# A change to a kernel

A Trainium2 kernel in raw Bass. Each change is traced through the code before it is run; then its result is given, and at the end why.

## The inputs

From the reference program:

~~~python
D_MODEL = 1024
BATCH = 1
SEQ = 512
DEPTH = 2
MLA_HEADS = 4
MLA_Q_LORA = 256
MLA_KV_LORA = 128
MLA_D_NOPE = 128
MLA_D_ROPE = 64
MLA_D_V = 128
ROPE_THETA = 10000.0
DIFF_HEADS = 4
DIFF_D_QK = 64
DIFF_D_V = 2 * DIFF_D_QK
SSD_HEADS = 16
SSD_HEAD_DIM = 64
SSD_D_INNER = SSD_HEADS * SSD_HEAD_DIM
SSD_GROUPS = 4
SSD_STATE = 128
SSD_CONV = 4
SSD_CHUNK = 128
SSD_CONV_DIM = SSD_D_INNER + 2 * SSD_GROUPS * SSD_STATE
D_MIX = MLA_HEADS * MLA_D_V + DIFF_HEADS * DIFF_D_V + SSD_D_INNER
IN_SIZES = (MLA_Q_LORA, MLA_KV_LORA, MLA_D_ROPE,
            DIFF_HEADS * 2 * DIFF_D_QK, DIFF_HEADS * 2 * DIFF_D_QK, DIFF_HEADS * DIFF_D_V,
            SSD_D_INNER, SSD_CONV_DIM, SSD_HEADS)
N_IN = sum(IN_SIZES)
MOE_GROUPS = 4
MOE_EXPERTS_PER_GROUP = 8
N_EXPERTS = MOE_GROUPS * MOE_EXPERTS_PER_GROUP
MOE_TOP_K = 2
D_EXPERT = 512
MOE_BLOCK = 128
Q_BLOCK = 128
NORM_EPS = 1e-6
SUBLN_EPS = 1e-5
kernel_name = 'hybrid_mla_diff_ssd_hmoe'
~~~

The reference program's inputs, by name, type and shape:

~~~text
x: float32 [1, 512, 1024]
c: float32 [1, 1024]
positions: int32 [1, 512]
w_ada: float32 [2, 1024, 6144]
b_ada: float32 [2, 6144]
norm1_w: float32 [2, 1024]
w_in: float32 [2, 1024, 5072]
mla_q_norm_w: float32 [2, 256]
mla_w_uq: float32 [2, 256, 768]
mla_kv_norm_w: float32 [2, 128]
mla_w_ukv: float32 [2, 128, 1024]
diff_lambda: float32 [2, 4, 64]
diff_subln_w: float32 [2, 128]
ssd_conv_w: float32 [2, 4, 2048]
ssd_conv_b: float32 [2, 2048]
ssd_dt_bias: float32 [2, 16]
ssd_a_log: float32 [2, 16]
ssd_d: float32 [2, 16]
ssd_norm_w: float32 [2, 1024]
w_out: float32 [2, 2048, 1024]
norm2_w: float32 [2, 1024]
router_w_group: float32 [2, 1024, 4]
router_b_group: float32 [2, 4]
router_w_expert: float32 [2, 1024, 32]
router_b_expert: float32 [2, 32]
exp_w_gate: float32 [2, 32, 1024, 512]
exp_w_up: float32 [2, 32, 1024, 512]
exp_w_down: float32 [2, 32, 512, 1024]
final_norm_w: float32 [1024]
~~~

## The kernel

This version passes the check below. Parts that the changes do not touch are left out, as marked.

~~~python
import math
from contextlib import ExitStack
import numpy as np
import concourse.bass as bass
from concourse import mybir
F32 = mybir.dt.float32
F32R = mybir.dt.float32r
BF16 = mybir.dt.bfloat16
I32 = mybir.dt.int32
U32 = mybir.dt.uint32
ALU = mybir.AluOpType
ACT = mybir.ActivationFunctionType
AX = mybir.AxisListType.X
P = 128
T, D, L = 512, 1024, 2
TT, KT = T // P, D // P
NH = 4
# ... lines 18 to 21 left out
NG, NE_G = 4, 8
NE = NG * NE_G
# ... lines 24 to 29 left out
DIFF_SCALE = DQK ** -0.5
# ... lines 31 to 36 left out
CH = 512
CHE = KT * CH
C_ID, C_U, C_SU, C_ONE, C_CM = 0, 128, 256, 384, 512
C_D4, C_D32, C_E32, C_K8, C_INV, C_PH, C_HALF, C_SEL = 1024, 1028, 1060, 1092, 1100, 1101, 1102, 1103
C_PART = 1104
C_GRP, C_HEAD, C_SUM = 1106, 1122, 1126
C_N = 1142
B_DTB, B_ALOG, B_D, B_RB, B_LAM, B_LI = 0, 16, 32, 48, 84, 340
B_N = 343
R_CW, R_CB, R_QN, R_KN, R_SUB, R_NW1, R_BADA, R_NW2, R_N = 0, 64, 80, 82, 83, 84, 92, 108, 116
R_LANES, R_CYC, R_SETS, R_THR, R_FORCE, R_KROW, R_KCOL, R_EROW, R_ECOL, R_HALF, R_PERM = \
    0, 192, 236, 332, 380, 383, 415, 416, 417, 418, 419
R_ALL = 547
def routing_constants():
    i = np.arange(P)
    r = np.zeros((P, R_ALL), np.float32)
# ... lines 53 to 61 left out
    first = -np.arange(NE, dtype=np.float32)
# ... lines 63 to 127 left out
CHUNKS = [("I", j) for j in range(10)] + ["U"] + [("A", j) for j in range(4, 12)] \
# ... lines 129 to 139 left out
def hybrid_kernel(nc, x, c, positions, w_ada, b_ada, norm1_w, w_in, mla_q_norm_w, mla_w_uq, mla_kv_norm_w, mla_w_ukv,
# ... lines 141 to 144 left out
    with ExitStack() as ctx:
        at = {}
        def sb(name, shape, dt=F32):
            at[name] = (nc.sbuf_base + 31) // 32 * 32
            return ctx.enter_context(nc.sbuf_tensor(name, shape, dt))
        def sem(name):
            s = ctx.enter_context(nc.semaphore(name))
            layer_sems.append(s)
            return s
# ... lines 154 to 158 left out
        X = sb("x_sb", [P, TT, D])
        HT = sb("ht", [P, KT, T])
        MOD = sb("mod", [P, 6, D])
        YA = sb("ya", [P, 2, NH, T])
        F = sb("f_area", [P, 6144])
        TRIG = sb("trig", [P, T])
        CON = sb("con", [P, C_N])
        IDB = sb("ident_bf", [P, P], BF16)
        CMB = sb("causal_bf", [P, P], BF16)
        GSEL = sb("group_sel", [P, 16], F32R)
        BC = sb("bc", [P, B_N])
        COLS = sb("cols", [P, R_N])
        MCOL = sb("mod_cols", [P, 2 * KT])
        COND = sb("cond", [P, KT])
        SM = sb("small", [P, 832])
        WR = sb("w_router", [P, KT, NG + NE])
        PAY = sb("pay", [P, TT, 2, 4], F32R)
        TBI = sb("tables", [P, 5, V_MAX], I32)
        EBC = sb("small_experts", [1, 2, V_MAX], I32)
        EID = sb("eid", [1, 48], I32)
        GIDX = [sb(f"gidx{s}", [P, 1], U32) for s in range(2)]
        SIDX = sb("sidx", [P, 2], U32)
        WIDX = [sb(f"widx{k}", [P, 1], U32) for k in range(2)]
        WROW0 = sb("first_rows", [P, 1], U32)
# ... lines 183 to 187 left out
        def fa(at, *shape):
            n = int(np.prod(shape))
            v = F[:, at:at + n]
            return v if len(shape) == 1 else v.rearrange("p (a b) -> p a b", a=shape[0])
        XS, Z, BTOK, BT, CT = ov(0, TT, DI), ov(4096, TT, DI), ov(8192, TT, T), ov(10240, SG, T), ov(12288, SG, T)
        CV = [ov(14336, T), ov(14848, T)]
        SX = [ov(15360, T), ov(15872, T)]
# ... lines 195 to 203 left out
        YT1, YT2, JSS = fa(4096, 512), fa(4608, 512), fa(5120, 256)
        DTG, WDT = fa(4096, T), fa(5248, KT, 2 * SH)
        ROT = fa(3072, T)
        DIST = fa(0, TT, T)
        SQB, RSB = fa(2048, T), fa(2560, T)
        CS = [fa(3584 + 512 * m, T) for m in range(3)]
        POSR = fa(5632, T)
        ADS = [MOD[:, 2 + j // 2, (j % 2) * CH:(j % 2 + 1) * CH] for j in range(4)]
        ADA_SLOT, ADA_BANK = (2, 3, 5, 4), (0, 1, 5, 6)
# ... lines 213 to 221 stand in the diff
            return ("ring", j * CHE) if j < 2 else ("ov", (j - 2) * CHE)
        W_L = [rounded(f"w_low{j}", *at_slot(j), CHE) for j in range(6)]
        W_H = [rounded(f"w_high{k}", "f_area", 2048 * k, 2048) for k in range(2)]
        yaf = YA[:, :, :, :].rearrange("p a h t -> p (a h t)")
        htf = HT[:, :, :].rearrange("p k t -> p (k t)")
        HN_H, HN_L = rounded("hn_high", "ya", 0, KT, T), rounded("hn_low", "mod", 2 * D, KT, T)
# ... lines 228 to 233 left out
        XTA = MOD[:, 3].rearrange("p (k t) -> p k t", k=KT)
        HTA = MOD[:, 1, 512:1024].rearrange("p (k t) -> p k t", k=4)
        XGB, YBB, HB = F[0:64, 4096:5120], fa(5632, 512), MOD[0:64, 0, 0:512]
        XTB = fa(5120, KT, 64)
# ... lines 238 to 244 left out
        ID, UU, SU, ONE = (CON[:, a:a + P] for a in (C_ID, C_U, C_SU, C_ONE))
# ... lines 246 to 251 left out
        SS, MS, RS = sm(0, TT), sm(4, TT), sm(8, TT)
        DTT, ADT, ACS, NACS, EACS, DEND, ETOT, STMP = (sm(16 + 64 * k, TT, SH) for k in range(8))
# ... lines 254 to 268 left out
        GCOL, SCOL = sm(712, KT), sm(720, KT)
# ... lines 270 to 279 left out
        def routing(at, n, rows=P):
            return rtf[0:rows, at:at + n]
        BANKS = ctx.enter_context(nc.psum_tensor("banks", [P, 8, 512], F32))
        PS = [BANKS[:, b, :] for b in range(8)]
# ... lines 284 to 289 left out
        s_late = sem("s_late")
# ... lines 291 to 346 left out
        s_xr = sem("s_xr")
        s_res = sem("s_res")
# ... lines 349 to 355 stand in the diff
        s_ntf = sem("s_ntf")
        s_lg = sem("s_lg")
        s_ge = sem("s_ge")
        s_gf = sem("s_gf")
        s_oh = sem("s_oh")
        s_pp = sem("s_pp")
# ... lines 362 to 374 left out
        s_xta = sem("s_xta")
        s_xbt = sem("s_xbt")
        s_xtb = sem("s_xtb")
# ... lines 378 to 397 left out
        s_gd = [kept_sem("s_gd0"), kept_sem("s_gd1")]
# ... lines 399 to 417 left out
        s_fout = kept_sem("s_fout")
        s_fw = kept_sem("s_fw")
        s_fst = kept_sem("s_fst")
        s_tick = kept_sem("s_tick")
        block = ctx.enter_context(nc.Block())
        N_PAR, N_PAR2 = 16 * 8, 16 * 10
        def acc_bank(name):
            n = ACC[name]
            return PS[n % 2], s_accf[n % 2], n // 2 + 1
        def tr_bank(name):
            n = TRN[name]
# ... lines 429 to 448 left out
            tile = (("X", 4 * j + 3) if j < 4 else
                    (("DQ", "DK", "DV")[j - 6], 3) if j < 9 else ("C", 3))
            return s_acc, ACC[tile] + 1
        def tiles4(bank):
            return bank[:, :].rearrange("p (k j) -> p k j", k=4)
# ... lines 454 to 465 left out
        def every_nth(v, n, k):
            return v.rearrange("p (d k) -> p k d", k=n)[:, k, :]
# ... lines 468 to 471 left out
        def _(sp):
# ... lines 473 to 476 left out
            sp.dma_start(SM[:, 304:816].bitcast(I32), positions.partition_broadcast(P)).then_inc(s_con, 16)
            sp.dma_start(X[:, :, :], x.rearrange("a (t p) d -> p (a t) d", p=P)).then_inc(s_x0, 16)
            def load_ada(layer, j):
                sp.dma_start(SLOT[ADA_SLOT[j]].rearrange("p (k n) -> p k n", k=KT),
                             w_ada[layer, :, j * CH:(j + 1) * CH].rearrange("a (k p) n -> p (a k) n", p=P)).then_inc(s_ada[j], 16)
            def load_rows(layer):
                for first, n, src in ((R_NW2, 8, norm2_w[layer]), (R_NW1, 8, norm1_w[layer]), (R_BADA, 16, b_ada[layer, 0:2 * D]),
                                      (R_CB, 16, ssd_conv_b[layer]), (R_QN, 2, mla_q_norm_w[layer]), (R_KN, 1, mla_kv_norm_w[layer]),
                                      (R_SUB, 1, diff_subln_w[layer])):
                    sp.dma_start(ROWS[first:first + n, :], src.rearrange("a (m p) -> (a m) p", p=P)).then_inc(s_par, 16)
                sp.dma_start(ROWS[R_CW:R_CW + 64, :], ssd_conv_w[layer].rearrange("a k (m p) -> (a k m) p", p=P)).then_inc(s_par, 16)
            for j in range(4):
# ... lines 489 to 492 left out
            with sp.Fori(0, L) as l:
                def rows(w, o, n):
                    return w[bass.ds(l, 1), :, o:o + n].rearrange("a (k p) n -> p (a k) n", p=P)
                def load_chunk(n):
# ... lines 497 to 500 left out
                    if name[0] == "A":
                        sp.dma_start(tiles, rows(w_ada, name[1] * CH, CH)).then_inc(landed, 16)
                    elif name == ("I", 9):
                        for a, b, o in ((0, 448, 0), (448, 480, 416), (480, 512, 384)):
                            sp.dma_start(tiles[:, :, a:b], rows(w_in, o, b - a)).then_inc(landed, 16)
                    elif name[0] == "I":
                        sp.dma_start(tiles, rows(w_in, IN_COLS[name[1]], CH)).then_inc(landed, 16)
                    elif name == "U":
                        uq = dst[:, 0:2048].rearrange("p (k h n) -> p k h n", k=2, h=NH)
                        for k in range(2):
                            src = mla_w_uq[bass.ds(l, 1), k * P:(k + 1) * P, :].rearrange("a p (h n) -> (a p) h n", h=NH)
                            for a, b, o in ((0, 192, 0), (192, 224, 160), (224, 256, 128)):
                                sp.dma_start(uq[:, k, :, a:b], src[:, :, o:o + b - a]).then_inc(landed, 16)
                        sp.dma_start(dst[:, 2048:3072],
                                     mla_w_ukv[bass.ds(l, 1)].rearrange("a p n -> (a p) n")).then_inc(landed, 16)
                    else:
                        j = name[1]
                        sp.dma_start(dst.rearrange("p (f n) -> p f n", f=4),
                                     w_out[bass.ds(l, 1), OUT_ROWS[j] * 512:(OUT_ROWS[j] + 1) * 512, :]
# ... lines 520 to 527 stand in the diff
                assert 16 * len(small) == N_PAR2
                load_chunk(0)
                load_chunk(1)
                for dst, src in small:
                    sp.dma_start(dst, src).then_inc(s_par2, 16)
                def load_bias(a, b):
                    sp.dma_start(MOD[:, a:b, :].rearrange("p a n -> p (a n)"),
                                 b_ada[bass.ds(l, 1), a * D:b * D].partition_broadcast(P)).then_inc(s_bada, 16)
                sp.dma_start(POSR.bitcast(I32), positions.partition_broadcast(P)).then_inc(s_pos, 16)
                for n in range(2, 4):
                    load_chunk(n)
                sp.dma_start(SNW, ssd_norm_w[bass.ds(l, 1)].partition_broadcast(P)).then_inc(s_late, 16)
                for n in range(4, NCH):
# ... lines 541 to 555 stand in the diff
                sp.dma_start(routing(0, R_ALL), k_route).then_inc(s_route, 16)
                store_normed(1)
                for m in range(4):
# ... lines 559 to 574 left out
                def no_more(s, loaded):
                    for m in (s, 2 + s, 4 + s):
                        sp.wait_ge(s_small[m], loaded * 16 + 16)
                        sp.sem_inc(s_small[m], 16 * V_MAX)
# ... lines 579 to 592 left out
                sp.dma_start(MOD[:, 0], final_norm_w.rearrange("(a d) -> a d", a=1).partition_broadcast(P)).then_inc(s_fw, 16)
                load_rows(bass.ds(following, 1))
                sp.wait_ge(s_fw, l * 16 + 16)
                sp.wait_ge(s_par, l * N_PAR + 2 * N_PAR)
                sp.sem_inc(s_end, 1)
                sp.wait_ge(s_end, l * 5 + 5)
                sp.sem_inc(s_tick, 1)
# ... lines 600 to 604 left out
                sp.sem_inc(s_clr, 1)
            for t in range(TT):
                sp.wait_ge(s_fout, t + 1)
                sp.dma_start(out[0, t * P:(t + 1) * P, :], X[:, t, :]).then_inc(s_fst, 16)
# ... lines 609 to 612 left out
        def _(pool):
# ... lines 614 to 617 left out
            def rstd(dst, src, n, done):
                pool.tensor_tensor(dst, src, half.broadcast_to([P, n]), ALU.pow).then_inc(done, 1)
# ... lines 620 to 622 left out
            with pool.Fori(0, L) as l:
# ... lines 624 to 626 left out
                def load_large(k, rows):
                    pool.indirect_dma_start(SLOT[2 + k], None, matrix_rows[k], bass.IndirectOffsetOnAxis(ap=rows, axis=0),
                                            bounds_check=L * NE * P - 1, oob_is_err=False).then_inc(s_wa[k], 16)
                pool.wait_ge(s_first, 1)
                pool.wait_ge(s_ya, 2 * NH)
                for k in range(3):
                    load_large(k, WROW0[:, 0:1])
# ... lines 634 to 649 stand in the diff
                pool.wait_ge(s_ta, 1)
                gather(0, TBI[:, 0, 0:1].bitcast(U32))
                pool.wait_ge(s_tb, 1)
# ... lines 653 to 656 left out
                def after(q, value):
                    pool.wait_ge(q, value)
                    pool.sem_inc(s_tick, 1)
                def next_column(dst, c, i, k):
                    n = dst.shape[0]
                    pool.tensor_copy(dst, TBI[0:n, c, bass.ds(i + 1, 1)].bitcast(U32)).then_inc(s_pch, 1)
                    after(s_pch, i * 4 + (2 + k))
                def cycle(i, ahead):
# ... lines 665 to 687 left out
                    if ahead:
                        pool.tensor_copy(SIDX[:, :], TBI[:, 2:4, bass.ds(i + 1, 1)].rearrange("p a b -> p (a b)").bitcast(U32)).then_inc(s_slot, 1)
# ... lines 690 to 694 left out
                pool.sem_inc(s_all, 1)
# ... lines 696 to 701 left out
                pool.sem_inc(s_end, 1)
                after(s_clr, l + 1)
        @block.scalar
        def _(act):
            act.wait_ge(s_pro, 1)
            act.activation(COND[:, :], PS[2][:, 0:KT], ACT.Silu).then_inc(s_proa, 1)
            def quarters_ahead(before):
                for j in range(4):
                    act.wait_ge(s_adq, before + (j + 1))
                    act.activation(ADS[j], PS[ADA_BANK[j]][:, :], ACT.Copy).then_inc(s_adc, 1)
            def scaled_ahead(before):
                act.wait_ge(s_rsx, before + 3)
                act.activation(HR[2], X[:, 2, :], ACT.Copy, scale=RS[:, 2:3]).then_inc(s_hr, 1)
            act.wait_ge(s_x0, 16)
            for t in range(TT):
                if t:
                    act.wait_ge(s_ssx, t)
                act.activation(JUNK1, X[:, t, :], ACT.Square, accum_out=SS[:, t:t + 1]).then_inc(s_ssx, 1)
# ... lines 720 to 723 left out
            with act.Fori(0, L) as l:
                chain = [0]
                def link(ins):
                    chain[0] += 1
                    ins.then_inc(s_ach, 1)
                    act.wait_ge(s_ach, chain[0])
# ... lines 730 to 735 left out
                for t in range(TT):
                    for q in range(2):
                        bank, free, _ = tr_ready(("H", t, q))
                        act.activation(HT[:, 4 * q:4 * q + 4, t * P:(t + 1) * P], tiles4(bank), ACT.Copy).then_inc(free, 1)
                def quarters(j):
# ... lines 741 to 743 left out
                    act.activation(APS[j % 2], bank[:, :], ACT.Copy).then_inc(free, 1)
                    act.wait_ge(free, k)
                    act.sem_inc(s_mrow, 1)
                bank, free, _ = tr_ready("P")
                act.activation(COLS[:, :], bank[:, 0:R_N], ACT.Copy).then_inc(free, 1)
                def in_high(u):
# ... lines 750 to 752 left out
                    if 2 <= u < X_UNITS:
                        act.wait_ge(s_acc, ACC[("X", 2 * u - 3)] + 1)
# ... lines 755 to 758 left out
                    act.activation(in_place(u), in_half(SLOT[in_slot(u)], u), ACT.Copy).then_inc(s_inh, 1)
                act.wait_ge(s_adm, l + 1)
                act.sem_inc(s_tick, 1)
                in_high(0)
                for k in range(KT):
                    act.wait_ge(s_hm, k + 1)
                    act.activation(HN_H[:, k, :], HT[:, k, :], ACT.Copy).then_inc(s_hnh, 1)
                in_high(1)
                for m in range(16):
                    if 1 <= m <= 12:
                        bank, free, _ = tr_ready(("T", m - 1))
                        dst = XS[:, :, (m - 1) * P:m * P] if m <= 8 else BTOK[:, :, (m - 9) * P:(m - 8) * P]
                        act.activation(dst, bank[:, :].rearrange("p (t n) -> p t n", t=TT), ACT.Copy).then_inc(free, 1)
# ... lines 772 to 777 left out
                act.activation(DTG, bank[:, :], ACT.Copy).then_inc(free, 1)
# ... lines 779 to 797 left out
                def squares(cc, hf):
# ... lines 799 to 802 left out
                    act.sem_inc(s_ssg, 1)
                def fill_out(k):
                    name, m = SSD_FILL[k]
                    bank, free, _ = acc_ready((name, m))
                    act.activation({"DQ": DQT, "DK": DKT, "DV": DVT}[name][:, m, :], bank[:, :], ACT.Copy,
                                   scale=DIFF_SCALE if name == "DQ" else 1.0).then_inc(free, 1)
                for cc in range(TT):
                    for g in range(SG):
# ... lines 811 to 814 left out
                        for h in range(4):
                            ins = act.activation(MT[g % 2][:, h, :], bank[:, h * P:(h + 1) * P], ACT.Exp,
                                                 bias=NACS[:, cc, 4 * g + h:4 * g + h + 1])
                        ins.then_inc(free, 1)
                        act.wait_ge(free, k)
                        act.sem_inc(s_mx, 1)
# ... lines 821 to 840 left out
                def turned(k):
# ... lines 842 to 845 left out
                    act.activation(PT[:, 0:i + 1, i * P:(i + 1) * P],
                                   PS[6][:, 0:(i + 1) * P].rearrange("p (j q) -> p j q", j=i + 1), ACT.Copy).then_inc(s_pt, 1)
                def rms_rows(name, n, eps, dst, done):
                    bank, free, k = acc_ready(name)
                    act.activation(dst, bank[:, :], ACT.Ln, scale=1.0 / n, bias=eps).then_inc(free, 1)
                    act.wait_ge(free, k)
                    act.activation(dst, dst, ACT.Exp, scale=-0.5).then_inc(done, 1)
                def filled(name):
# ... lines 854 to 862 left out
                    elif kind == "C" and m < 3:
                        bank, free, _ = acc_ready(name)
                        act.activation(CS[m], bank[:, :], ACT.Square).then_inc(s_csq, 1)
                        act.activation(CQT[:, m, :] if m < 2 else CKVT, bank[:, :], ACT.Copy).then_inc(free, 1)
                    elif kind == "Y":
                        bank, free, _ = acc_ready(name)
                        act.activation(HT[:, 4 * (m % 2):4 * (m % 2) + 4, m // 2 * P:(m // 2 + 1) * P], tiles4(bank), ACT.Copy).then_inc(free, 1)
                    elif kind in ("QN", "KN", "V"):
                        bank, free, _ = acc_ready(name)
                        dst = {"QN": QN, "KN": KN, "V": VT}[kind]
                        act.activation(dst[:, m, :], bank[:, :], ACT.Copy, scale=MLA_SCALE if kind == "QN" else 1.0).then_inc(free, 1)
                def inputs_high(j):
# ... lines 875 to 877 left out
                    act.activation(Y_H[j % 2][:, :, :], Y[j], ACT.Copy).then_inc(s_yh, 1)
                def out_high(v):
# ... lines 880 to 884 left out
                    act.activation(OUT_H[v % 2][:, :, :], out_half(SLOT[n % 2], v), ACT.Copy).then_inc(s_wh, 1)
# ... lines 886 to 914 left out
                def feature_major2(t):
                    act.wait_ge(s_nt, t + 1)
                    for q in ((1,) if t == 3 else (0, 1)):
                        ins = act.activation(H2T[:, 4 * q:4 * q + 4, t * P:(t + 1) * P],
                                             PS[2 * t + q][:, :].rearrange("p (k t) -> p k t", k=4), ACT.Copy)
# ... lines 920 to 928 stand in the diff
                    act.sem_inc(s_ss2, 1)
                    if t == 2:
# ... lines 931 to 936 left out
                act.activation(flat(GE), flat(GE), ACT.Exp).then_inc(s_gf, 1)
                act.wait_ge(s_ge, 2)
# ... lines 939 to 951 stand in the diff
                    act.activation(HB, PS[5][64:128, :], ACT.Silu).then_inc(s_gsb, 1)
                    act.wait_ge(s_htb, i + 1)
                    act.activation(HTB[:, :, :], PS[6][:, 0:256].rearrange("p (k t) -> p k t", k=4), ACT.Copy).then_inc(s_htbe, 1)
# ... lines 955 to 962 left out
                for t in range(TT):
                    act.wait_ge(s_res, t + 1)
                    act.wait_ge(s_ssx, l * TT + (TT + t))
                    act.activation(JUNK1, X[:, t, :], ACT.Square, accum_out=SS[:, t:t + 1]).then_inc(s_ssx, 1)
                scaled_ahead(l * TT + TT)
                act.sem_inc(s_end, 1)
                act.wait_ge(s_clr, l + 1)
                act.sem_inc(s_tick, 1)
        @block.vector
        def _(dve):
# ... lines 973 to 998 left out
            dve.sem_inc(s_prod, 1)
            def mean_ahead(t, before):
                dve.wait_ge(s_ssx, before + (t + 1))
                dve.tensor_scalar(MS[:, t:t + 1], SS[:, t:t + 1], 1.0 / D, EPS, ALU.mult, ALU.add).then_inc(s_msx, 1)
            def normed_ahead(t, before):
                dve.wait_ge(s_rsx, before + (t + 1))
                dve.tensor_scalar(HR[t], X[:, t, :], RS[:, t:t + 1], None, ALU.mult).then_inc(s_hr, 1)
# ... lines 1006 to 1009 left out
            with dve.Fori(0, L) as l:
                chain = [0]
                def link(ins):
                    chain[0] += 1
                    ins.then_inc(s_dch, 1)
                    dve.wait_ge(s_dch, chain[0])
                def signal(ins, q, n=1):
                    link(ins)
                    dve.sem_inc(q, n)
# ... lines 1019 to 1033 left out
                dve.sem_inc(s_tick, 1)
                link(dve.tensor_tensor(MCOL[:, :], PS[4][:, 0:2 * KT], COLS[:, R_BADA:R_BADA + 2 * KT], ALU.add))
                shift, scale = MCOL[:, 0:KT], MCOL[:, KT:2 * KT]
                link(dve.scalar_tensor_tensor(scale, scale, 1.0, COLS[:, R_NW1:R_NW1 + KT], ALU.add, ALU.mult))
                def normed_low(k):
                    dve.wait_ge(s_hnh, k + 1)
                    dve.tensor_tensor(HN_L[:, k, :], HT[:, k, :], HN_H[:, k, :].bitcast(F32), ALU.subtract).then_inc(s_hnl, 1)
# ... lines 1041 to 1048 left out
                dve.wait_ge(s_par2, N_PAR2)
# ... lines 1050 to 1055 left out
                for m in range(16):
# ... lines 1057 to 1065 left out
                    dve.sem_inc(free, 1)
                    dve.sem_inc(s_conv, 1)
# ... lines 1068 to 1075 left out
                dve.sem_inc(s_dt1, 1)
# ... lines 1077 to 1091 left out
                dve.sem_inc(s_acs, 1)
# ... lines 1093 to 1102 left out
                dve.wait_ge(s_late, 16)
# ... lines 1104 to 1115 left out
                for cc in range(TT):
# ... lines 1117 to 1121 left out
                    dve.sem_inc(s_xw, 1)
                    for g in range(SG):
# ... lines 1124 to 1130 left out
                        cols = slice(512 * hf, 512 * hf + 512)
# ... lines 1132 to 1138 left out
                        dve.sem_inc(s_ydf, 1)
                        link(dve.tensor_tensor(YT1, YT1, YT2, ALU.add))
                        signal(dve.tensor_tensor(Z[:, cc, cols], YT1, Z[:, cc, cols], ALU.mult), s_yn)
                        if cc < TT - 1:
# ... lines 1143 to 1147 left out
                            dve.sem_inc(s_ste, 1)
# ... lines 1149 to 1195 left out
                def rotate(dst, bank, free, done, scale):
                    link(dve.scalar_tensor_tensor(dst, bank[0:64, :], scale, TRIG[0:64, :], ALU.mult, ALU.mult))
                    signal(dve.scalar_tensor_tensor(ROT[0:64, :], bank[64:128, :], scale, TRIG[64:128, :], ALU.mult, ALU.mult), free)
                    signal(dve.tensor_tensor(dst, dst, ROT[0:64, :], ALU.add), done)
                def filled(name):
                    kind, m = name
                    if kind == "B":
                        ada_row(m)
                    elif name == ("G", 0):
                        bank, free, _ = acc_ready(name)
                        link(dve.tensor_copy(SCOL, bank[:, KT:2 * KT]))
                        signal(dve.scalar_tensor_tensor(GCOL, bank[:, 0:KT], 1.0, COLS[:, R_NW2:R_NW2 + KT], ALU.add, ALU.mult), free)
                        dve.sem_inc(s_wr, 1)
                    elif name == ("G", 1):
                        bank, free, _ = acc_ready(name)
                        bias = BC[:, B_RB:B_RB + NG + NE]
                        signal(dve.tensor_tensor(bias, bias, bank[:, 0:NG + NE], ALU.add), free)
                        signal(dve.tensor_tensor(WR[:, :, :], WR[:, :, :],
                                                 GCOL.rearrange("p (k a) -> p k a", a=1).broadcast_to([P, KT, NG + NE]), ALU.mult), s_wr)
# ... lines 1215 to 1228 left out
                for u in range(UNITS_A + 4):
# ... lines 1230 to 1255 left out
                    if values_at(u) and u >= 22:
                        h = (u - 22) // 4
                        dve.wait_ge(s_pv, NH + h + 1)
                        signal(dve.tensor_copy(YA[:, 0, h, :], PS[7][:, :]), s_ya)
                    if u == 33:
                        inputs_low(0)
# ... lines 1262 to 1289 stand in the diff
                mean_square(1)
                norm2(0)
                residual(2)
                norm2(1)
                mean_square(2)
                residual(3)
                dve.wait_ge(s_nt, TT)
                signal(dve.tensor_copy(H2T[:, 0:4, 3 * P:4 * P], PS[6][:, :].rearrange("p (k t) -> p k t", k=4)), s_ntf)
                mean_square(3)
                for t in range(TT):
                    dve.wait_ge(s_lg, t + 1)
                    dve.wait_ge(s_rs, t + 1)
                    r = RS[:, t:t + 1]
                    dve.scalar_tensor_tensor(GL[:, t, :], PS[2 * t][:, 0:NG], r, BC[:, B_RB:B_RB + NG], ALU.mult, ALU.add)
                    link(dve.scalar_tensor_tensor(EL[:, t, :], PS[2 * t][:, NG:NG + NE], r, BC[:, B_RB + NG:B_RB + NG + NE], ALU.mult, ALU.add))
# ... lines 1305 to 1404 left out
                large, small, halves = PS[5], PS[6][0:64, :], PS[7]
# ... lines 1406 to 1423 left out
                dve.sem_inc(s_yea, 1)
                dve.sem_inc(s_yeb, 1)
                def cycle(i):
                    dve.wait_ge(s_gs, i + 1)
                    dve.wait_ge(s_unit, i * UNITS + U_UP)
                    dve.scalar_tensor_tensor(GSA, PS[3][:, :], WA[:, bass.ds(i, 1)], GSA, ALU.mult, ALU.mult).then_inc(s_ha, 1)
# ... lines 1430 to 1432 left out
                    for q in range(2):
                        dve.wait_ge(s_unit, i * UNITS + (U_DOWN0 + q))
                        cols = slice(q * CH, (q + 1) * CH)
                        dve.tensor_tensor(YBA[:, cols], PS[2 + q][:, :], MOD[:, 5, cols], ALU.mult).then_inc(s_yea, 1)
                    dve.wait_ge(s_unit, i * UNITS + U_SMALL_DOWN)
                    for g in range(4):
                        rows, cols = slice(32 * g, 32 * g + 32), slice(g % 2 * CH, (g % 2 + 1) * CH)
# ... lines 1440 to 1462 left out
        def _(pe):
# ... lines 1464 to 1466 left out
            ln = dict(start=True, stop=True)
# ... lines 1468 to 1486 left out
            with pe.Fori(0, L) as l:
# ... lines 1488 to 1501 left out
                def tile_of(v, t):
                    return v[:, t * P:(t + 1) * P]
# ... lines 1504 to 1535 left out
                def token_major(m):
                    bank = begin_tr(("T", m))
                    pe.wait_ge(s_sx, m + 1)
                    src = SX[m % 2] if m < 8 else BT[:, m - 8, :]
# ... lines 1540 to 1608 left out
                def ssd_group(cc, g):
# ... lines 1610 to 1618 left out
                    cols = slice(g * 256, g * 256 + 256)
# ... lines 1620 to 1674 left out
                def diff_scores(u):
# ... lines 1676 to 1678 left out
                    for m in range(2):
                        b, rows = 2 * (u % 2) + m, slice(64 * m, 64 * m + 64)
                        ins = pe.matmul(PS[2 + b][:, 0:(i + 1) * P], DQT[rows, h, i * P:(i + 1) * P], DKT[rows, h, 0:(i + 1) * P], **ln)
                    ins.then_inc(s_sc, 1)
                def mla_scores(u):
# ... lines 1684 to 1697 left out
                    pe.matmul(tile_of(out_, i), CMB[:, :], IDB[:, :], start=False, stop=True).then_inc(s_sc, 1)
                def latent(name):
# ... lines 1700 to 1711 left out
                    else:
                        bank = begin(name)
                        pe.matmul(bank[:, :].rearrange("p (h n) -> p h n", h=NH), tile_of(CKVT, h), ukv[:, :, P:2 * P], **ln).then_inc(s_acc, 1)
# ... lines 1715 to 1725 left out
                    ins.then_inc(s_acc, 1)
                def router_columns(m):
                    bank = begin(("G", m))
# ... lines 1729 to 1735 stand in the diff
                            ins = pe.matmul(bank[:, 0:NG + NE], SCOL[:, k:k + 1].broadcast_to([P, P]), WR[:, k, :], start=(k == 0), stop=(k == KT - 1))
                    ins.then_inc(s_acc, 1)
                def fill_attention(name):
# ... lines 1739 to 1761 left out
                for u in range(UNITS_A + 4):
# ... lines 1763 to 1766 left out
                    if norm_at(u):
# ... lines 1768 to 1770 left out
                        pe.matmul(bank[:, :], ONE, SQB, **ln).then_inc(s_acc, 1)
# ... lines 1772 to 1777 left out
                        fill_attention(name)
                def turn_tokens(t):
# ... lines 1780 to 1786 stand in the diff
                pe.wait_ge(s_ex, 48)
                pe.wait_ge(s_pt, 32)
                pe.wait_ge(s_ya, 2 * NH)
                def out_group(j, t, q):
                    slot = CHN[("O", j)] % 2
                    w_h, w_l = OUT_H[q], out_half(W_L[slot], q)
                    for f in range(4):
                        first, last = j == 0 and f == 0, j == 3 and f == 3
# ... lines 1795 to 1813 left out
                for t in range(2, TT):
                    out_group(3, t, 0)
                    out_group(3, t, 1).then_inc(s_o, 1)
                    if t == 2:
                        turn_tokens(0)
                        turn_tokens(1)
                turn_tokens(2)
                pe.wait_ge(s_wr, 2)
                def logits(t):
                    pe.wait_ge(s_ntf, (1, 2, 3, 5)[t])
                    for k in range(KT):
                        ins = pe.matmul(PS[2 * t][:, 0:NG + NE], tile_of(H2T[:, k, :], t), WR[:, k, :], start=(k == 0), stop=(k == KT - 1))
                    ins.then_inc(s_lg, 1)
# ... lines 1827 to 1837 stand in the diff
                    pe.matmul(PS[1][0:NE, 0:NE], ONE[:, 0:NE], MM[:, t, :], start=(t == 0), stop=(t == TT - 1))
                for t in range(TT):
# ... lines 1840 to 1847 left out
                pe.matmul(PS[1][0:1, 132:135], ONE[0:NE, 0:1], NV, **ln).then_inc(s_base, 1)
# ... lines 1849 to 1854 left out
                pe.matmul(PS[3][0:1, 64:64 + 2 * V_MAX], routing(R_ECOL, 1, NE), OHV[:, 1:3, :], **ln).then_inc(s_wt, 1)
# ... lines 1856 to 1864 left out
                pe.matmul(PS[7][:, 0:V_MAX], routing(R_PERM, P, 64), SLS, **ln).then_inc(s_tabs, 1)
# ... lines 1866 to 1868 left out
                def turn_large(i, count):
                    pe.wait_ge(s_gd[0], count)
                    for k in range(KT):
                        ins = pe.transpose(tile_of(PS[k // 4], k % 4), every_nth(XGA, KT, k), ID)
                    ins.then_inc(s_xt, 1)
                def cycle(i, ahead):
# ... lines 1875 to 1889 stand in the diff
                    ins.then_inc(s_hta, 1)
                    pe.wait_ge(s_xtb, i + 1)
                    for m in range(4):
                        pe.wait_ge(s_small[m], i * 16 + 16)
                    for d in range(KT):
                        for g in range(4):
                            w = (ups, gates)[g // 2][g % 2]
                            ins = pe.matmul(PS[5][32 * g:32 * g + 32, :], XTB[:, d, 32 * (g % 2):32 * (g % 2) + 32], w[:, d, :],
# ... lines 1898 to 1906 left out
                    pe.sem_inc(s_tick, 1)
# ... lines 1908 to 1929 left out
                pe.sem_inc(s_end, 1)
                pe.wait_ge(s_clr, l + 1)
                pe.sem_inc(s_tick, 1)
# ... lines 1933 to 1936 left out
def kernel(**inputs):
# ... lines 1938 to 1944 left out
    h2_rows = nc.dram_tensor("h2_rows", (T, D), F32, kind="Internal").ap()
# ... lines 1946 to 1950 left out
~~~

## The check

Each version is built for the chip and then run in the instruction-level simulator with its race detector on. The run must end, and the outputs must be finite and agree with the reference within bounds. A version can fail by a data race, a semaphore race, a deadlock, NaN or inf, wrong values, a read of memory that it has not written, or a refusal by the build. The simulator fills memory that was never written with NaN and refuses most reads of bytes that still belong to an earlier tile. The race detector takes semaphore waits and drains, with what follows from them, as order. Queue order serves between TensorE's matmuls and transposes, except in the row-tile case below; on another engine it does not order a compute instruction's write after an earlier compute instruction's read, whatever the distance. It also counts as data races, when nothing orders them, two engines on one PSUM bank and 32-partition quadrant, reads included; two matmuls from different row tiles of one tiling mode into one bank and quadrant; and two Pool instructions in which different Q7 cores both read or both write the same 16 partitions, the cores being counted from each operand's start partition. A wait on an engine's compute instruction covers its earlier compute instructions. Most reads of SBUF or PSUM bytes last written under another tensor's name are refused, padding included.

## Change 1, to the kernel above

~~~diff
--- before.py
+++ after.py
@@ -213,9 +213,9 @@
         APS = [fa(4096, CH), fa(4608, CH)]
         HR = [fa(0, D), fa(1024, D), fa(2048, D), fa(4096, D)]
         JUNK1 = fa(3072, D)
-        H2T, H2R = HT, [fa(4096, D), fa(5120, D), MOD[:, 1]]
+        H2T, H2R = HT, [fa(4096, D), fa(5120, D), MOD[:, 1], MOD[:, 4]]
         JUNK2 = MOD[:, 0]
-        NW2, SNW = MOD[:, 0], MOD[:, 1]
+        SNW = MOD[:, 1]
         def rounded(name, region, first, *shape):
             return nc.alloc_sbuf_tensor_at(name, [P, *shape], F32R, offset=at[region] + 4 * first)
         def at_slot(j):
@@ -349,7 +349,6 @@
         s_ss2 = sem("s_ss2")
         s_wr = sem("s_wr")
         s_xs = sem("s_xs")
-        s_xg = sem("s_xg")
         s_h2 = sem("s_h2")
         s_h2st = sem("s_h2st")
         s_nt = sem("s_nt")
@@ -520,8 +519,8 @@
                                      .rearrange("a (f p) n -> p (a f) n", p=P)).then_inc(landed, 16)
                 small = [(BC[:, B_LAM:B_LAM + 256], diff_lambda[bass.ds(l, 1)].rearrange("a k d -> a (k d)").partition_broadcast(P)),
                          (WDT[:, :, :], rows(w_in, O_DT - SH, 2 * SH)),
-                         (WR[:, :, 0:NG], rows(router_w_group, 0, NG)),
-                         (WR[:, :, NG:], rows(router_w_expert, 0, NE))]
+                         (WR[:, :, 0:NG], router_w_group[bass.ds(l, 1)].rearrange("a (p k) n -> p (a k) n", p=P)),
+                         (WR[:, :, NG:], router_w_expert[bass.ds(l, 1)].rearrange("a (p k) n -> p (a k) n", p=P))]
                 for at, n, w in ((B_DTB, SH, ssd_dt_bias), (B_ALOG, SH, ssd_a_log), (B_D, SH, ssd_d),
                                  (B_RB, NG, router_b_group), (B_RB + NG, NE, router_b_expert), (B_LI, 3, k_lam)):
                     small.append((BC[:, at:at + n], w[bass.ds(l, 1)].partition_broadcast(P)))
@@ -541,15 +540,13 @@
                     load_chunk(n)
                     if n == CHN[("I", 7)]:
                         load_bias(2, 6)
-                    if CHUNKS[n] == "U":
-                        sp.dma_start(NW2, norm2_w[bass.ds(l, 1)].partition_broadcast(P)).then_inc(s_late, 16)
                 def load_small(m, e):
                     w = (exp_w_gate, exp_w_gate, exp_w_up, exp_w_up, exp_w_down, exp_w_down)[m][bass.ds(l, 1), bass.ds(e, 1)]
                     sp.dma_start(SMALL_SLOTS[m].rearrange("p (k n) -> p k n", k=KT if m < 4 else 4),
                                  w.rearrange("a b (p k) n -> p (a b k) n", p=P)).then_inc(s_small[m], 16)
                 def store_normed(t):
-                    sp.wait_ge(s_h2, t + 1)
-                    sp.dma_start(h2_rows[t * P:(t + 1) * P, :], H2R[t % 3]).then_inc(s_h2st, 16)
+                    sp.wait_ge(*((s_h2, t + 1) if t < 2 else (s_xs, t - 1)))
+                    sp.dma_start(h2_rows[t * P:(t + 1) * P, :], H2R[t]).then_inc(s_h2st, 16)
                     sp.wait_ge(s_h2st, 16 * (t + 1))
                 store_normed(0)
                 sp.wait_ge(s_o, TT)
@@ -634,16 +631,12 @@
                 for t in range(TT):
                     pool.wait_ge(s_ms, t + 1)
                     rstd(RS[:, t:t + 1], MS[:, t:t + 1], 1, s_rs)
-                for t in (2, 3):
-                    pool.wait_ge(s_xs, t - 1)
-                    pool.tensor_tensor(H2R[t % 3], H2R[t % 3], MOD[:, 4], ALU.mult).then_inc(s_xg, 1)
-                    pool.wait_ge(s_xg, t - 1)
-                    pool.tensor_tensor(H2R[t % 3], H2R[t % 3], MOD[:, 3], ALU.add).then_inc(s_h2, 1)
                 pool.wait_ge(s_xr, TT)
                 pool.memset(XGA, 0.0).then_inc(s_pch, 1)
-                pool.wait_ge(s_h2st, 16 * TT)
+                pool.wait_ge(s_h2st, 16)
                 pool.memset(XGB, 0.0).then_inc(s_pch, 1)
                 pool.wait_ge(s_pch, 2)
+                pool.wait_ge(s_h2st, 16 * TT)
                 def gather(s, rows):
                     pool.indirect_dma_start((XGA, XGB)[s], None, h2_rows, bass.IndirectOffsetOnAxis(ap=rows, axis=0),
                                             bounds_check=T - 1, oob_is_err=False).then_inc(s_gd[s], 16)
@@ -920,9 +913,7 @@
                     ins.then_inc(s_ntf, 1)
                 def scaled(t):
                     act.wait_ge(s_rs, t + 1)
-                    if t == 3:
-                        act.wait_ge(s_h2st, 16)
-                    act.activation(H2R[t % 3], X[:, t, :], ACT.Copy, scale=RS[:, t:t + 1]).then_inc(s_xs, 1)
+                    act.activation(H2R[t], X[:, t, :], ACT.Copy, scale=RS[:, t:t + 1]).then_inc(s_xs, 1)
                 for t in range(TT):
                     act.wait_ge(s_xr, t + 1)
                     link(act.activation(JUNK2, X[:, t, :], ACT.Square, accum_out=SS[:, t:t + 1]))
@@ -939,13 +930,18 @@
                 act.activation(RW, RW, ACT.Exp).then_inc(s_gf, 1)
                 def rows_large(count):
                     act.wait_ge(s_xt, count)
-                    act.activation(XTA[:, 0:4, :], tiles4(PS[0]), ACT.Copy)
-                    act.activation(XTA[:, 4:8, :], tiles4(PS[1]), ACT.Copy).then_inc(s_xta, 1)
+                    for k in range(KT):
+                        ins = act.activation(XTA[:, k, :], PS[k // 4][:, (k % 4) * P:(k % 4 + 1) * P], ACT.Identity,
+                                             scale=GCOL[:, k:k + 1], bias=SCOL[:, k:k + 1])
+                    ins.then_inc(s_xta, 1)
                 def cycle(i, ahead):
                     act.wait_ge(s_unit, i * UNITS + U_GATE)
                     act.activation(GSA, PS[2][:, :], ACT.Silu).then_inc(s_gs, 1)
                     act.wait_ge(s_xbt, i + 1)
-                    act.activation(XTB[:, :, :], PS[4][:, :].rearrange("p (k t) -> p k t", k=KT), ACT.Copy).then_inc(s_xtb, 1)
+                    for k in range(KT):
+                        ins = act.activation(XTB[:, k, :], PS[4][:, 64 * k:64 * k + 64], ACT.Identity,
+                                             scale=GCOL[:, k:k + 1], bias=SCOL[:, k:k + 1])
+                    ins.then_inc(s_xtb, 1)
                     act.wait_ge(s_hta, i + 1)
                     act.activation(HTA[:, :, :], tiles4(PS[0]), ACT.Copy).then_inc(s_htae, 1)
                     act.wait_ge(s_unit, i * UNITS + U_SMALL)
@@ -1262,28 +1258,23 @@
                         out_low(0)
                 out_low(1)
                 inputs_low(1)
-                dve.wait_ge(s_late, 32)
-                link(dve.scalar_tensor_tensor(MOD[:, 4], MOD[:, 4], 1.0, NW2, ALU.add, ALU.mult))
                 for j in range(1, 4):
                     out_low(2 * j)
                     out_low(2 * j + 1)
                     if j < 3:
                         inputs_low(j + 1)
                 def residual(t):
-                    if t >= 3:
-                        dve.wait_ge(s_h2st, 16 * (t - 2))
                     dve.wait_ge(s_o, t + 1)
                     for q in range(2):
                         cols = slice(q * CH, (q + 1) * CH)
-                        link(dve.tensor_tensor(H2R[t % 3][:, cols], PS[2 * t + q][:, :], MOD[:, 2, cols], ALU.mult))
-                    signal(dve.tensor_tensor(X[:, t, :], X[:, t, :], H2R[t % 3], ALU.add), s_xr)
+                        link(dve.tensor_tensor(H2R[t][:, cols], PS[2 * t + q][:, :], MOD[:, 2, cols], ALU.mult))
+                    signal(dve.tensor_tensor(X[:, t, :], X[:, t, :], H2R[t], ALU.add), s_xr)
                 def mean_square(t):
                     dve.wait_ge(s_ss2, t + 1)
                     signal(dve.tensor_scalar(MS[:, t:t + 1], SS[:, t:t + 1], 1.0 / D, EPS, ALU.mult, ALU.add), s_ms)
                 def norm2(t):
                     dve.wait_ge(s_rs, t + 1)
-                    link(dve.scalar_tensor_tensor(H2R[t % 3], X[:, t, :], RS[:, t:t + 1], MOD[:, 4], ALU.mult, ALU.mult))
-                    signal(dve.tensor_tensor(H2R[t % 3], H2R[t % 3], MOD[:, 3], ALU.add), s_h2)
+                    signal(dve.tensor_scalar(H2R[t], X[:, t, :], RS[:, t:t + 1], None, ALU.mult), s_h2)
                 residual(0)
                 residual(1)
                 mean_square(0)
@@ -1729,7 +1720,7 @@
                     if m == 0:
                         evacuated(pe, ("B", 9))
                         for k in range(2 * KT):
-                            ins = pe.matmul(bank[:, k:k + 1], tile_of(MOD[:, 4 - k // KT], k % KT), ID[:, 0:1], **ln)
+                            ins = pe.matmul(bank[:, k:k + 1], every_nth(MOD[:, 4 - k // KT], KT, k % KT), ID[:, 0:1], **ln)
                     else:
                         pe.wait_ge(s_wr, 1)
                         for k in range(KT):
@@ -1780,7 +1771,7 @@
                     pe.wait_ge(s_xr, t + 1)
                     for q in range(2):
                         for k in range(4):
-                            ins = pe.transpose(tile_of(PS[2 * t + q], k), tile_of(X[:, t, :], 4 * q + k), ID)
+                            ins = pe.transpose(tile_of(PS[2 * t + q], k), every_nth(X[:, t, :], KT, 4 * q + k), ID)
                     ins.then_inc(s_nt, 1)
                 evacuated(pe, ("G", 0))
                 evacuated(pe, ("G", 1))
@@ -1827,11 +1818,10 @@
                 def keep_busy(bank, n):
                     for _ in range(n):
                         pe.matmul(bank[:, :], IDB[:, :], CMB[:, :].rearrange("p (a l) -> p a l", a=1).broadcast_to([P, 4, P]), **ln)
-                for t in range(3):
+                logits(0)
+                turn_tokens(3)
+                for t in range(1, TT):
                     logits(t)
-                turn_tokens(3)
-                keep_busy(PS[1], 4)
-                logits(3)
                 keep_busy(PS[1], 24)
                 pe.wait_ge(s_oh, 1)
                 for t in range(TT):
@@ -1875,15 +1865,16 @@
                     pe.wait_ge(s_xta, i + 1)
                     pe.wait_ge(s_yea, i * 2 + 1)
                     for k, (w, bank) in enumerate(((w_gate, PS[2]), (w_up, PS[3]))):
+                        if k:
+                            pe.wait_ge(s_gd[1], i * 16 + 16)
+                            pe.sem_inc(s_tick, 1)
+                            for d in range(KT):
+                                ins = pe.transpose(PS[4][:, 64 * d:64 * d + 64], every_nth(XGB, KT, d), ID[0:64, 0:64])
+                            ins.then_inc(s_xbt, 1)
                         pe.wait_ge(s_wa[k], i * 16 + 16)
                         for d in range(KT):
                             ins = pe.matmul(bank[:, :], XTA[:, d, :], w[:, d, :], start=(d == 0), stop=(d == KT - 1))
                         ins.then_inc(s_unit, 1)
-                    pe.wait_ge(s_gd[1], i * 16 + 16)
-                    pe.sem_inc(s_tick, 1)
-                    for k in range(KT):
-                        ins = pe.transpose(PS[4][:, 64 * k:64 * k + 64], every_nth(XGB, KT, k), ID[0:64, 0:64])
-                    ins.then_inc(s_xbt, 1)
                     pe.wait_ge(s_ha, i + 1)
                     for k in range(4):
                         ins = pe.transpose(tile_of(PS[0], k), every_nth(GSA, 4, k), ID)
~~~

### Trace

1. Hunks in order.
- H2R gains a fourth buffer, MOD[:, 4], and NW2 (MOD[:, 0]) goes.
- s_xg goes.
- WR loads change from row k*128+p to row p*8+k.
- The NW2 load on s_late goes. store_normed waits s_h2 for t<2 and s_xs for t>=2, and indexes H2R[t].
- Pool loses the modulation of tiles 2 and 3. The XGB memset waits s_h2st 16, and the gathers wait 64.
- ACT scaled(t) writes H2R[t] with no store wait.
- ACT applies GCOL and SCOL while filling XTA and XTB from PS[0], PS[1], PS[4].
- DVE loses the MOD[:, 4] fold and the store wait, and norm2 only scales by RS.
- PE columns of G0 use every_nth over MOD[:, 4] and MOD[:, 3].
- turn_tokens uses every_nth over X.
- PE order becomes logits(0), turn_tokens(3), logits(1..3), and keep_busy(PS[1], 4) goes.
- The PS[4] transposes move between the gate and up matmuls.

2. Does H2R[3] = MOD[:, 4] collide with the G0 read? `residual(3)` waits `s_o` at 4. PE reads MOD[:, 4] in router_columns(0), earlier in its queue, and DVE itself evacuated G0 before starting residuals. The wait on the later PE instruction covers it. `signal(... s_xr)` then completes before `scaled(3)`, which waits s_rs 4, fed by s_ms 4, issued by DVE after residual(3). This closes.

3. Store counts. DVE signals s_h2 twice, for t=0 and t=1, and store_normed waits 1 and 2. For t=2 and 3 the waits are s_xs 1 and 2, the same values Pool used before for these tiles. The calls of scaled are left out, but those removed waits show that they come in the order 2, 3. Each store waits 16*(t+1) before the next, so 16 on s_h2st can only mean store 0.

4. XGB = F[0:64, 4096:5120] overlaps H2R[0] only. Store 0 is its last reader, and Pool waits 16 before the memset. XGA is cleared after s_xr 4. The gathers read h2_rows after `s_h2st, 16 * TT`. XTB at F 5120 overlaps H2R[1], and is filled only after a gather, hence after all four stores. XTA in MOD[:, 3] is likewise later than G0. Later users of MOD[:, 4] are left out. Nothing printed conflicts.

5. s_late: SNW adds 16 and `dve.wait_ge(s_late, 16)` meets it. The other load and its wait of 32 are both gone. This closes.

6. Feature layout. X, XGA and XGB transposes by every_nth put feature p*8+k at [p, k]. WR now holds the same row, and so do the expert weights, loaded with "(p k)". SCOL takes shift[p*8+k]. GCOL is `bank[:, 0:KT] + 1` times `COLS[:, R_NW2:R_NW2 + KT]`. That column block comes from load_rows: `src.rearrange("a (m p) -> (a m) p", p=P)`, so ROWS[m, p] is norm2_w[m*128+p], and its transpose gives COLS[p, m] = norm2_w[m*128+p]. At p=1, k=0 the scale is feature 8 and the weight is feature 1. The diff leaves load_rows alone. Before the change both used m*128+p. The values are wrong unless norm2_w is uniform, and the draw of norm2_w is not in the printed lines. This is a possible fault seen only in the outputs.

7. ACT scale and bias. GCOL and SCOL are [P, 1] SBUF columns and the destination is SBUF. The Trainium skill's ScalarE page gives func(scale*in + bias) with per-partition operands, so the form is legal. The final instruction of each loop of eight signals, and a wait on it covers the earlier ones. Both columns are written in the `("G", 0)` branch long before. Zero rows of XGA now become SCOL after the bias, finite. Whether padding rows are weighted zero rests on omitted lines.

8. PE cycle: the PS[4] transposes now precede the up matmuls. PS[4] was last read by ACT into XTB in the preceding cycle, and PE waited `s_xtb, i + 1` in that cycle. XGB's gather is awaited first. The gather does not depend on the up unit of the same cycle in any printed line. Closed as far as printed.

9. PE reordering and banks. turn_tokens(3) writes PS[6] and PS[7] after `s_xr` 4, so residual(3) has read them. logits(3) writes PS[6] after s_ntf 5. PS[1] for keep_busy was read by feature_major2(0), covered by s_ntf. No cycle arises either: residual(3) needs s_o 4, s_rs 2 and s_ss2 3, none of which need logits(1).

10. Are the s_ntf thresholds still unambiguous? The incrementers are ACT, `ins.then_inc(s_ntf, 1)` once per feature_major2(t), and DVE, `signal(dve.tensor_copy(H2T[:, 0:4, 3 * P:4 * P], ...), s_ntf)` once. The total is 5. PE waits `(1, 2, 3, 5)[t]`.
- Before: waits 1, 2 and 3 all came on PE ahead of turn_tokens(3). DVE's increment sits behind `dve.wait_ge(s_nt, TT)`, and the fourth s_nt comes from turn_tokens(3). So DVE could not contribute to 1, 2 or 3.
- Now: logits(0) waits 1 (ACT only, sound). turn_tokens(3) raises s_nt to 4. DVE may then copy and increment before PE has passed the waits of 2 and 3.

11. Does something else order ACT's second and third increments ahead of DVE's? The DVE predecessors are residual(0..3), mean_square(0..2), norm2(0) and norm2(1). The latest ACT event among them is s_ss2 at 3. ACT issues `act.sem_inc(s_ss2, 1)` and only afterwards reaches the omitted lines 931 to 936, where the feature_major2 calls must stand. So feature_major2(2) follows the third s_ss2 increment on ACT, and DVE is not held by it. On PE, turn_tokens(3) waits only `s_xr, t + 1`, plus logits(0)'s s_ntf 1. s_xr comes from DVE. No path leads from ACT's third s_ntf increment to DVE's.

12. Values: with ACT at 2 (tiles 0 and 1 copied) and the DVE copy done, s_ntf is 3. `pe.wait_ge(s_ntf, 3)` passes and logits(2) reads H2T tile 2, possibly unwritten by ACT, and writes PS[4] while ACT may still read it. With ACT done three times it is also 3. Two different sets of increments meet one wait. The same may hold for 2. logits(3)'s wait for 5 needs every increment and stays sound.

13. Weighing. Step 10's fault lies in the ordering itself, whatever the timing, and is met during layer 0, before any output exists. The data race on H2T tile 2 and PS[4] is its consequence. Step 6's layout mismatch would appear only in the final comparison, and depends on the drawn weights. The forecast is a semaphore race on s_ntf at the waits ahead of logits(1) or logits(2).

Verdict before the run: it fails with a semaphore race (chance of passing: 5 in 100).

### Result

The version failed with a semaphore race.

~~~text
SemaphoreRace: DVE (I-2919) increments semaphore 174:s_ntf from 4 to 5 and is not ordered after PE (I-5520)'s wait for it >= 2, which can be met by Activation (I-1621) (incremented it to 2) and also by this update: on hardware the wait may pass after either.
~~~

## Trying a fix

Steps 10 to 12 found it. DVE's I-2919 is the H2T copy's increment of s_ntf from 4 to 5; I-5520 is PE's wait for 2 in logits(1), met by ACT's I-1621. Ordering DVE after three ACT increments also protects the wait for 3 and keeps the early turn_tokens(3).

~~~diff
--- before.py
+++ after.py
@@ -1286,4 +1286,5 @@
                 residual(3)
                 dve.wait_ge(s_nt, TT)
+                dve.wait_ge(s_ntf, 3)
                 signal(dve.tensor_copy(H2T[:, 0:4, 3 * P:4 * P], PS[6][:, :].rearrange("p (k t) -> p k t", k=4)), s_ntf)
                 mean_square(3)
~~~

DVE's increment now follows the increments counted by the waits for 1, 2 and 3; the wait for 5 needs all. No deadlock is expected: before the change, logits(2) already needed ACT's third increment before turn_tokens(3), the DVE copy and mean_square(3). No count changes. The main risk is step 6: GCOL pairs shifted columns with norm2_w in the old layout, which gives wrong values unless the weights are uniform. Chance of passing: 60 in 100.

The patched version gave wrong values.

~~~text
output 0 (1, 512, 1024): relative error 1.203e-01 (under 2e-2 is asked for); farthest at (0, 6, 356): 1.515256404876709 for -1.4879076480865479
~~~

### A second try, on top of the first

The first fault is gone: the version now runs to its end, and the error that step 6 foresaw shows. At [p, k], every_nth gives X and the scale columns feature p*8+k, and WR holds that row. GCOL still multiplies by COLS[p, R_NW2+k], which load_rows makes norm2_w[k*128+p]. At p=1, k=0 feature 8 gets the weight of feature 1. GCOL feeds WR, XTA and XTB, so routing and experts are wrong. SCOL comes from every_nth alone and is right. The repair must supply norm2_w[p*8+k]. A contiguous (p k) load into GCOL, taking the place on s_late of the removed NW2 load, gives it without strided elements; DVE waits for 32 and multiplies in place.

~~~diff
--- before.py
+++ after.py
@@ -541,4 +541,6 @@
                     if n == CHN[("I", 7)]:
                         load_bias(2, 6)
+                    if CHUNKS[n] == "U":
+                        sp.dma_start(GCOL, norm2_w[bass.ds(l, 1)].rearrange("a (p k) -> p (a k)", p=P)).then_inc(s_late, 16)
                 def load_small(m, e):
                     w = (exp_w_gate, exp_w_gate, exp_w_up, exp_w_up, exp_w_down, exp_w_down)[m][bass.ds(l, 1), bass.ds(e, 1)]
@@ -1201,5 +1203,6 @@
                         bank, free, _ = acc_ready(name)
                         link(dve.tensor_copy(SCOL, bank[:, KT:2 * KT]))
-                        signal(dve.scalar_tensor_tensor(GCOL, bank[:, 0:KT], 1.0, COLS[:, R_NW2:R_NW2 + KT], ALU.add, ALU.mult), free)
+                        dve.wait_ge(s_late, 32)
+                        signal(dve.scalar_tensor_tensor(GCOL, bank[:, 0:KT], 1.0, GCOL, ALU.add, ALU.mult), free)
                         dve.sem_inc(s_wr, 1)
                     elif name == ("G", 1):
~~~

All factors at [p, k] now name feature p*8+k. s_late again reaches 32 with its second load where it stood before the change, so the wait for 16 should stay sound. U precedes the A chunks that G0 needs, so no cycle is seen. The risk is GCOL, columns 712 to 719 of SM: its bytes must be free from the U load to G0, and overlapping views may stand in left-out lines. The prologue's positions there are likely consumed by then. Chance of passing: 80 in 100.

The patched version passed the check.

The pass confirms both patches together: the ordering fault and the layout mismatch are cured, and the early `turn_tokens(3)` stays; the patched version was not run on a chip. DVE's tile 3 copy gives up running ahead of ACT's third increment. The free `GCOL` bytes rested on left-out lines; the pass bears them out. The `R_NW2` rows in `load_rows` have no printed reader now.

## Why change 1 failed

The deciding rule is that of the check's wait for at least a count: an increment which the wait did not count, but by which it can also be met in place of a counted one, must be ordered after the wait, or after the increments that it counted. Before change 1, PE's program order supplied the first: the waits for 1, 2 and 3 stood ahead of `turn_tokens(3)`, which releases DVE's copy. The first patch supplies the second: DVE follows ACT's third increment.

The second fault has its own rule: a per-feature factor must be stored in the same feature order as the data that it multiplies. Before the change the weight column in `COLS`, the scale columns, the transposes of `X` and the router rows all followed m*128+p.

A chip would be exposed to the first fault too: with ACT at 2, DVE's increment makes 3, and `logits(2)` may read `H2T` tile 2 before ACT has written it, and write `PS[4]` while ACT reads it (not run). For tile 1 the message bears the same out: DVE's increment is ordered neither after the wait for 2 nor after the ACT increment which that wait counts. The Trainium skill's architecture page says that engines synchronise only through semaphores.

The trace in hindsight. The forecast was right: steps 10 to 12 hold and decided it. Step 12 worked its example at the wait for 3 and said that the same may hold for 2; the message names 2. Step 11 placed the `feature_major2` calls in left-out lines, and steps 4, 7 and 8 also rested on such lines. Step 6 holds as well and names a second fault, which the race hid: with only the race mended, the error was 1.203e-01 against the bound of 2e-2, and the patched version, which changes the order of the weight, passed. The drawn `norm2_w` is therefore not uniform.

To carry over. When a change moves an instruction ahead of waits on a counter that two engines increment, check whether the moved instruction releases one incrementer, and whether each intermediate threshold can still be met by only the intended increments. When a change reorders features, follow every per-feature factor back to its load.
